# A change to a kernel

A Trainium2 kernel in Tile. Each change is traced through the code before it is run; then its result is given, and at the end why.

## The inputs

From the reference program:

~~~python
D_MODEL = 2048
BATCH = 1
SEQ = 256
DEPTH = 1
N_MIXERS = 3
N_HEADS = 16
HEAD_DIM = D_MODEL // N_HEADS
D_FF = 4 * D_MODEL
CONV_WIDTH = 31
MOBA_BLOCK = 256
MOBA_TOPK = 3
MOBA_Q_CHUNK = 16
FOX_Q_BLOCK = 128
NORM_EPS = 1e-6
NEG_INF = -1e30
LAYER_MIXERS = tuple(i % N_MIXERS for i in range(DEPTH))
N_CONV = LAYER_MIXERS.count(0)
N_MOBA = LAYER_MIXERS.count(1)
N_FOX = LAYER_MIXERS.count(2)
HEAD_DIM_2 = 128
N_HEADS_A = D_MODEL // 256
N_KV_A = max(1, N_HEADS_A // 4)
N_HEADS_B = D_MODEL // 256
GRID_W = 64
NA_ROWS = 8
NA_COLS = 16
Q_BLOCK = 128
ROPE_THETA = 10000.0
ROPE_AXIS_DIM = HEAD_DIM_2 // 2
D_FF_2 = -(-(8 * D_MODEL) // (3 * 256)) * 256
IN_SPLITS = (
    N_HEADS_A * HEAD_DIM_2,
    N_KV_A * HEAD_DIM_2,
    N_KV_A * HEAD_DIM_2,
    N_HEADS_B * HEAD_DIM_2,
    N_HEADS_B * HEAD_DIM_2,
    N_HEADS_B * HEAD_DIM_2,
    D_MODEL,
    D_MODEL,
)
D_IN = sum(IN_SPLITS)
_drawn_inputs = setup_inputs
def setup_inputs(seed=0):
    out = dict(first_inputs(seed))
    for name, value in second_inputs(seed + 1).items():
        if name != "x":
            out[name + "_2"] = value
    return out
def setup_inputs(seed=0):
    import zlib
    import numpy as np
    out = dict(_drawn_inputs(seed))
    spreads = {}
    factors = {'norm1_g': 4.596,
     'norm2_g': 3.33,
     'conv_b_in': 4.764,
     'conv_ln_g': 4.229,
     'conv_ln_b': 4.739,
     'conv_b_out': 2.927,
     'b_ada_2': 5.749,
     'norm1_w_2': 8.0,
     'q_norm_w_2': 8.0,
     'k_norm_w_2': 8.0,
     'nat_rpb_2': 51.242,
     'norm2_w_2': 6.909,
     'conv_dw_b': 3.667}
    for name, (base, spread) in spreads.items():
        noise = np.random.default_rng([zlib.crc32(name.encode()), seed]).standard_normal(out[name].shape)
        drawn = base * np.exp(spread * noise) if base else spread * noise
        out[name] = jnp.asarray(drawn.astype(out[name].dtype))
    for name, factor in factors.items():
        out[name] = (out[name] * factor).astype(out[name].dtype)
    return out
~~~

## The kernel

This version passes the check below. Parts that the changes do not touch are left out, as marked.

~~~python
import math
from contextlib import ExitStack, contextmanager
import numpy as np
import concourse.bass as bass
import concourse.tile as tile
from concourse import mybir
F32 = mybir.dt.float32
F32R = mybir.dt.float32r
AF = mybir.ActivationFunctionType
ALU = mybir.AluOpType
AX = mybir.AxisListType
P = 128
D = 2048
KB = D // P
S = 256
HD = 128
GRID_W = 64
NA_ROWS = 8
NA_COLS = 16
CONV_W = 31
D_FF = 8192
D_FF2 = 5632
EPS = 1e-6
SCALE = HD ** -0.5
FF_GROUPS = (16, 14, 14)
AHEAD = 1
CONV_PACE = 1.1
LN_STEPS = 6
WOUT_PACE = 1.2
MLP_PACE = 0.64
MERGE_PACE = 1.5
FFN_PACE = 0.18
QKV_PACE = 0.3
EARLY = 6
SLICES = 8
NATIVE = (8, 11, 14)
PE_CONV = (4, 10, 14, 15)
POOL_CONV = (1, 3, 5, 7, 9, 12)
NPROD = 8
NU = 7
PAD = 4
TAPS = 8
POOL_TAPS = 8
LAG = 2
RING = 6
QKV_ORDER = [8, 9, 10, 11, *range(8)] + [b + i for i in range(8) for b in (12, 20, 28)]
_VEC = [
    ("c", 16), ("c_2", 16), ("norm1_g", 16), ("norm2_g", 16), ("mod_b", 96),
    ("conv_b_in", 32), ("conv_dw_b", 16), ("conv_ln_g", 16), ("conv_ln_b", 16),
    ("conv_b_out", 16), ("norm1_w_2", 16), ("norm2_w_2", 16), ("b_ada_2", 96),
    ("final_w_2", 16), ("q_norm_w_2", 1), ("k_norm_w_2", 1), ("conv_dw_w", 16 * CONV_W),
    ("conv_pe_w", 32 * len(PE_CONV)),
]
VOFF = {}
# ... lines 55 to 58 left out
NVEC = _o
C_ID, C_COS, C_SIN, C_ROT, C_FLIP, C_MASK, C_REP, NCONST = 0, 128, 384, 640, 768, 896, 960, 992
class Builder:
    def __init__(self, ctx, tc, a):
        self.tc, self.nc, self.a = tc, tc.nc, a
        pool = lambda n, b, **k: ctx.enter_context(tc.tile_pool(name=n, bufs=b, **k))
        self.big = pool("big", 1)
        self.wp = pool("wp", 4)
        self.sp = pool("sp", 4)
        self.tp = pool("tp", 8)
        self.ps = pool("ps", 5, space=bass.MemoryType.PSUM)
        self.n = 0
        self.jobs = []
        self.rate = self.due = 0.0
        self.stages = []
        self.between = None
        self.plan, self.ahead = self.weights(), []
    @contextmanager
    def in_order(self):
        block = self.nc.cur_bb.bb.instructions
        n = len(block)
        yield
        last = {}
        for i in block[n:]:
            if i.engine in last:
                self.tc.add_manual_dep(
                    i, last[i.engine],
                    mybir.DependencyInfo(mybir.DependencyClass.NoSync, mybir.DependencyReason.DATA),
                    reason="in_order")
            last[i.engine] = i.name
    def nm(self, s):
        self.n += 1
        return f"{s}_{self.n}"
    def t1(self, w=S):
        return self.tp.tile([P, w], F32, tag="t1", name=self.nm("t1"))
    def t2(self):
        return self.tp.tile([P, 2, S], F32, tag="t2", bufs=2, name=self.nm("t2"))
    def small(self, w=16):
        return self.tp.tile([P, w], F32, tag="sm", bufs=4, name=self.nm("sm"))
    def keep(self, shape, name):
        return self.big.tile(shape, F32, tag=name, name=name)
    def mmps(self):
        return self.ps.tile([P, 2 * S], F32, tag="mm", name=self.nm("mm"))
    def aux(self):
        return self.ps.tile([P, 2 * S], F32, tag="aux", bufs=3, name=self.nm("aux"))
    def vec(self, name, i=0, n=1):
        o = VOFF[name] + i
        return self.vecs[:, o:o + n]
    def split(self, hi, lo, src):
        self.nc.scalar.copy(hi, src)
        self.nc.vector.tensor_tensor(out=lo, in0=src, in1=hi, op=ALU.subtract)
    def weights(self):
        a = self.a
        out = []
        for j in range(EARLY, 16):
            out += [(a["conv_in"][16 + j], 16, j not in NATIVE), (a["conv_in"][j], 16)]
        out += [(a["conv_out"][j], 16) for j in range(16)]
        for g in range(4):
            out += [(a["w1"][g * 16 + j], 16) for j in range(16)]
            out += [(a["w2"][j][:, g * D:(g + 1) * D], 16) for j in range(16)]
        out += [(a["win"][b], 16) for b in QKV_ORDER]
        out += [(a["win"][b], 16) for b in (36, 52)]
        for j in range(16):
            if j < 15:
                out += [(a["win"][b + j + 1], 16) for b in (36, 52)]
            out.append((a["oab"][j], 16))
        out += [(a["wout"][j], 16) for j in range(16)]
        f0 = 0
        for n in FF_GROUPS:
            out += [((a["wg"] if j % 2 == 0 else a["wu"])[f0 + j // 2], 16) for j in range(2 * n)]
            out += [(a["wd"][j][:, f0 * P:(f0 + n) * P], n) for j in range(16)]
            f0 += n
        return out
    def take(self):
        while self.plan and len(self.ahead) <= AHEAD:
            self.ahead.append(self.load_w(*self.plan.pop(0)))
        return self.ahead.pop(0)
    def load_w(self, src, nk=16, parted=True):
        w = self.wp.tile([P, nk, P], F32, tag="wf", name=self.nm("wf"))
        self.nc.sync.dma_start(out=w, in_=src.rearrange("p (k c) -> p k c", c=P))
        if not parted:
            return w
        parts = []
        for k0 in range(0, nk, 8):
            n = min(8, nk - k0)
            wh = self.sp.tile([P, n, P], F32R, tag="wh", name=self.nm("wh"))
            wl = self.sp.tile([P, n, P], F32R, tag="wl", name=self.nm("wl"))
            self.nc.scalar.copy(wh, w[:, k0:k0 + n, :])
            if self.between:
                self.between()
            self.nc.vector.tensor_tensor(out=wl, in0=w[:, k0:k0 + n, :], in1=wh, op=ALU.subtract)
            parts.append((wh, wl))
        return parts
    def mm(self, ps, w, k, x, first, last):
        wh, wl = w[k // 8]
        h, l = wh[:, k % 8, :], wl[:, k % 8, :]
        for i, (a, b) in enumerate(((h, 0), (h, 1), (l, 0))):
            self.nc.tensor.matmul(ps, lhsT=a, rhs=x[:, b], start=(first and i == 0), stop=(last and i == 2))
    def mm_group(self, ws, x, ks, xs=None):
        xs = xs or ks
        pss = [self.mmps()[:, :S] for _ in ws]
        for i, (k, kx) in enumerate(zip(ks, xs)):
            for ps, w in zip(pss, ws):
                self.mm(ps, w, k, x[:, kx], i == 0, i == len(ks) - 1)
        return pss
    def linear(self, n, x, nk, evict, step=None, lead=3):
        j = 0
        while j < n:
            g = lead if j == 0 else 1
            g = min(g, n - j)
            ws = [self.take() for i in range(g)]
            pss = self.mm_group(ws, x, list(range(nk)))
            for i in range(g):
                evict(j + i, pss[i])
                if step:
                    step()
            j += g
    def mod_part(self, src, part, cvec, bias, out):
        nc = self.nc
        H = D // 2
        red = self.small()
        for half in range(2):
            acc = self.wp.tile([P, H], F32, tag="acc", bufs=1, name=self.nm("acc"))
            c0 = part * D + half * H
            for k in range(0, KB, 2):
                w = self.wp.tile([P, 2, H], F32, tag="wf", name=self.nm("wm"))
                nc.sync.dma_start(out=w, in_=src[k * P:(k + 2) * P, c0:c0 + H].rearrange("(k p) c -> p k c", p=P))
                for i in range(2):
                    if k + i == 0:
                        nc.vector.tensor_scalar_mul(acc, w[:, 0], cvec[:, 0:1])
                    else:
                        nc.vector.scalar_tensor_tensor(out=acc, in0=w[:, i], scalar=cvec[:, k + i:k + i + 1], in1=acc,
                                                       op0=ALU.mult, op1=ALU.add)
                yield
            for g in range(2):
                tr = self.aux()
                for j in range(4):
                    nc.tensor.transpose(tr[:, j * P:(j + 1) * P], acc[:, (4 * g + j) * P:(4 * g + j + 1) * P],
                                        self.ident)
                nc.vector.tensor_reduce(out=red[:, 8 * half + 4 * g:8 * half + 4 * g + 4],
                                        in_=tr.rearrange("p (j k) -> p j k", k=P), op=ALU.add, axis=AX.X)
        nc.vector.tensor_add(out=out, in0=red, in1=bias)
        yield
    def mod_part_pe(self, src, part, cpad, bias, out):
        nc = self.nc
        row = self.aux()
        for k in range(KB):
            w = self.wp.tile([P, D], F32, tag="wf", name=self.nm("wm"))
            nc.sync.dma_start(out=w, in_=src[k * P:(k + 1) * P, part * D:(part + 1) * D])
            for j in range(4):
                nc.tensor.matmul(row[32 * j:32 * j + 32, :], lhsT=cpad[:, k], rhs=w[:, j * 512:(j + 1) * 512],
                                 start=(k == 0), stop=(k == KB - 1), skip_group_check=True)
            yield
        rows = self.t2().rearrange("p a t -> p (a t)")
        nc.scalar.copy(rows, row)
        tr = self.aux()
        for b in range(4):
            nc.tensor.transpose(tr[:, b * P:(b + 1) * P], rows[:, b * P:(b + 1) * P], self.ident)
        nc.vector.tensor_tensor(out=out.rearrange("p (j b) -> p j b", j=4),
                                in0=tr.rearrange("p (b j c) -> p j b c", b=4, j=4)[:, :, :, 0],
                                in1=bias.rearrange("p (j b) -> p j b", j=4), op=ALU.add)
        yield
    def run(self, gen):
        for _ in gen:
            pass
    def pace(self, rate, wait=0):
        self.rate, self.due = rate, -wait * rate
    def step(self, n=None):
        self.due += self.rate if n is None else n
        while self.due >= 1 and self.jobs:
            self.due -= 1
            while self.jobs:
                try:
                    next(self.jobs[0])
                    break
                except StopIteration:
                    self.jobs.pop(0)
        if not self.jobs:
            self.due = 0.0
    def flush(self):
        while self.jobs:
            self.step(1)
    def advance(self):
        for g in list(self.stages):
            try:
                next(g)
            except StopIteration:
                self.stages.remove(g)
    def rstd(self, ps, out=None):
        nc = self.nc
        v, y, t = self.t1(), self.t1(), self.t1()
        nc.scalar.activation(y, ps, AF.Abs_reciprocal_sqrt, bias=self.eps)
        nc.vector.tensor_scalar_add(v, ps, EPS)
        nc.vector.tensor_tensor(out=t, in0=y, in1=y, op=ALU.mult)
        nc.vector.scalar_tensor_tensor(out=t, in0=t, scalar=-0.5, in1=v, op0=ALU.mult, op1=ALU.mult)
        r = self.t1() if out is None else out
        nc.vector.scalar_tensor_tensor(out=r, in0=t, scalar=1.5, in1=y, op0=ALU.add, op1=ALU.mult)
        return r
    def warm_rsqrt(self, src):
        d = self.small(1)
        self.nc.scalar.activation(d, src, AF.Abs_reciprocal_sqrt, scale=0.0, bias=self.eps)
    def square_sum(self, ps, src, j):
        nc = self.nc
        if j == 0:
            self.sqs = self.tp.tile([P, S], F32, tag="sqs", bufs=1, name=self.nm("sqs"))
            nc.scalar.activation(self.sqs, src, AF.Square)
            return
        sq = self.t1()
        nc.scalar.activation(sq, src, AF.Square)
        if j < KB - 1:
            nc.vector.tensor_tensor(out=self.sqs, in0=self.sqs, in1=sq, op=ALU.add)
        if j == KB - 2:
            nc.tensor.matmul(ps, lhsT=self.ones_d, rhs=self.sqs, start=True, stop=False)
        if j == KB - 1:
            nc.tensor.matmul(ps, lhsT=self.ones_d, rhs=sq, start=False, stop=True)
    def sq_into(self, ps, src, first, last, ones=None):
        sq = self.t1()
        self.nc.scalar.activation(sq, src, AF.Square)
        self.nc.tensor.matmul(ps, lhsT=self.ones_d if ones is None else ones, rhs=sq, start=first, stop=last)
    def norm_to(self, dst, ps, a, b):
        nc = self.nc
        r = self.rstd(ps)
        for kb in range(KB):
            h = self.t1()
            nc.vector.scalar_tensor_tensor(out=h, in0=self.x[:, kb], scalar=a[:, kb:kb + 1], in1=r,
                                           op0=ALU.mult, op1=ALU.mult)
            nc.scalar.activation(dst[:, kb, 0], h, AF.Identity, bias=b[:, kb:kb + 1])
            nc.vector.scalar_tensor_tensor(out=dst[:, kb, 1], in0=h, scalar=b[:, kb:kb + 1], in1=dst[:, kb, 0],
                                           op0=ALU.add, op1=ALU.subtract)
    def gain(self, name, sc, g):
        t = self.keep([P, 16], name)
        self.nc.vector.scalar_tensor_tensor(out=t, in0=sc, scalar=1.0, in1=g, op0=ALU.add, op1=ALU.mult)
        return t
    def actHL(self, tag):
        t = self.big.tile([P, KB * 2 * S + 64], F32R, tag=tag, name=self.nm(tag))
        return t[:, 4:4 + KB * 2 * S].rearrange("p (k a t) -> p k a t", a=2, t=S)
    def head_norm_rope(self, q, w):
        nc = self.nc
        ps = self.aux()
        self.sq_into(ps[:, :S], q, True, True, ones=self.ones_h)
        r = self.rstd(ps[:, :S])
        nc.vector.scalar_tensor_tensor(out=q, in0=q, scalar=w, in1=r, op0=ALU.mult, op1=ALU.mult)
        yield
        yield
        rot = self.aux()
        nc.tensor.matmul(rot[:, :S], lhsT=self.rot, rhs=q, start=True, stop=True)
        ta, tb = self.t1(), self.t1()
        nc.vector.tensor_tensor(out=ta, in0=q, in1=self.cos, op=ALU.mult)
        nc.vector.tensor_tensor(out=tb, in0=rot[:, :S], in1=self.sin, op=ALU.mult)
        nc.vector.tensor_tensor(out=q, in0=ta, in1=tb, op=ALU.add)
    def tokens_first(self, v, out):
        nc = self.nc
        tr = self.aux()
        for kb in range(2):
            nc.tensor.transpose(tr[:, kb * P:(kb + 1) * P], v[:, kb * P:(kb + 1) * P], self.ident)
        nc.scalar.copy(out, tr[:, :S])
    def attend(self, q, k, v, dst, bias=None):
        nc = self.nc
        sc = self.aux()
        for b in range(2):
            nc.tensor.matmul(sc[:, b * S:(b + 1) * S], lhsT=q[:, b * P:(b + 1) * P], rhs=k,
                             start=(b == 0), stop=(b == 1), skip_group_check=True)
        p = self.t2()
        m, l = self.small(2), self.small(2)
        if bias is None:
            src = sc.rearrange("p (b k) -> p b k", b=2)
            scale = SCALE
        else:
            src = p
            scale = 1.0
            for b in range(2):
                nc.vector.scalar_tensor_tensor(out=p[:, b], in0=sc[:, b * S:(b + 1) * S], scalar=SCALE, in1=bias[b],
                                               op0=ALU.mult, op1=ALU.add)
        nc.vector.tensor_reduce(out=m, in_=src, op=ALU.max, axis=AX.X)
        nc.vector.tensor_scalar_mul(m, m, -scale)
        for b in range(2):
# ... lines 335 to 342 left out
        for kb in range(2):
# ... lines 344 to 349 left out
        for kb in range(2):
            nc.tensor.matmul(o[:, :S], lhsT=v[:, kb * P:(kb + 1) * P], rhs=pt[:, kb], start=(kb == 0), stop=(kb == 1))
        self.split(dst[:, 0], dst[:, 1], o[:, :S])
    def build(self):
# ... lines 354 to 369 left out
        self.eps = self.keep([P, 1], "eps")
        nc.vector.memset(self.eps, EPS)
        self.ones_h = self.keep([P, P], "ones_h")
# ... lines 373 to 376 left out
        mod = lambda b, i: mods[:, b * 96 + i * 16:b * 96 + (i + 1) * 16]
# ... lines 378 to 384 left out
        def mod_job_pe(i):
            return self.mod_part_pe(a["mod_w"], i - 2, cpad, self.vec("mod_b", i * 16, 16), mod(0, i))
        def mod_job(b, i):
            return self.mod_part(a["mod_w"] if b == 0 else a["w_ada"], i if b else i - 2, sc[:, b * 16:(b + 1) * 16],
                                 self.vec("mod_b" if b == 0 else "b_ada_2", i * 16, 16), mod(b, i))
        SH1, SC1, G1, SH2, SC2, G2 = range(6)
        front = self.big.tile([P, 2 * KB * S], F32, tag="uHL", name="front")
# ... lines 392 to 394 left out
        slots = self.big.tile([P, 4, D], F32, tag="m", name="slots")
        ring = [slots[:, n] for n in range(4)]
        ring += [front[:, KB * S + n * D:KB * S + (n + 1) * D] for n in range(RING - 4)]
        KS = KB // SLICES
        W = KS * P
        def load_mod(n):
            if n < 4 * SLICES:
                nc.sync.dma_start(out=ring[n % RING], in_=a["mod_a"][n // 4, n % 4])
        def load_early(s):
            out = []
            for c0, n in ((0, 8), (8, 4)):
                w = self.wp.tile([P, n * W], F32, tag="wf", name=self.nm("we"))
                nc.sync.dma_start(out=w, in_=a["cin0"][s][:, c0 * W:(c0 + n) * W])
                out += [w[:, q * W:(q + 4) * W] for q in range(0, n, 4)]
            return out
        def mod_slice(s):
            row = self.aux()
            for g in range(4):
                for i in range(4):
                    nc.tensor.matmul(row[32 * i:32 * i + 32, :], lhsT=cpad[:, 4 * g + i],
                                     rhs=ring[(4 * s + g) % RING][:, i * 512:(i + 1) * 512], start=(g == 0),
                                     stop=(g == 3), skip_group_check=True)
                load_mod(4 * s + g + RING)
            rows = self.t2().rearrange("p a t -> p (a t)")
            nc.scalar.copy(rows, row)
            return rows
        def scaled(s):
            for kb in range(s * KS, (s + 1) * KS):
                nc.vector.tensor_tensor(out=xn[:, kb], in0=x[:, kb], in1=r, op=ALU.mult)
        def h_slice(s, rows):
            tr = self.aux()
            for b in range(4):
                nc.tensor.matmul(tr[:, b:b + 1], lhsT=rows[:, b * P:(b + 1) * P], rhs=sel, start=(b == 0),
                                 stop=(b == 3), skip_group_check=True)
            k0 = s * KS
            scl, shf, av = mod(0, SC1)[:, k0:k0 + KS], mod(0, SH1)[:, k0:k0 + KS], a1[:, k0:k0 + KS]
            nc.vector.tensor_tensor(out=scl, in0=tr[:, :KS], in1=self.vec("mod_b", SC1 * 16 + k0, KS), op=ALU.add)
            nc.vector.scalar_tensor_tensor(out=av, in0=scl, scalar=1.0, in1=self.vec("norm1_g", k0, KS),
                                           op0=ALU.add, op1=ALU.mult)
            nc.vector.tensor_tensor(out=shf, in0=tr[:, KS:2 * KS], in1=self.vec("mod_b", SH1 * 16 + k0, KS),
                                    op=ALU.add)
            for kb in range(k0, k0 + KS):
                nc.scalar.activation(xn[:, kb], xn[:, kb], AF.Identity, scale=a1[:, kb:kb + 1],
                                     bias=mod(0, SH1)[:, kb:kb + 1])
                self.split(h[:, kb, 0], h[:, kb, 1], xn[:, kb])
        def split_early(w):
            wh = self.sp.tile([P, 4, KS, P], F32R, tag="wh", name=self.nm("wh"))
            wl = self.sp.tile([P, 4, KS, P], F32R, tag="wl", name=self.nm("wl"))
            self.split(wh.rearrange("p c k n -> p (c k n)"), wl.rearrange("p c k n -> p (c k n)"), w)
            return wh, wl
        def early(s, q, part, cs=range(4)):
            wh, wl = part
            for c in cs:
                i, half = divmod(4 * q + c, 2)
                dst = pairs[i][:, half * S:(half + 1) * S]
                for kk in range(KS):
                    k = s * KS + kk
                    for n, (w, b) in enumerate(((wh, 0), (wh, 1), (wl, 0))):
                        nc.tensor.matmul(dst, lhsT=w[:, c, kk], rhs=h[:, k, b],
                                         start=(k == 0 and n == 0 and half == 0),
                                         stop=(k == KB - 1 and n == 2 and half == 1), skip_group_check=True)
        pairs = [self.mmps() for i in range(EARLY - 1)] + [self.aux()]
        for n in range(4):
            load_mod(n)
        we = load_early(0)
        nc.sync.dma_start(out=const[:, :late_c], in_=a["const"][:, :late_c])
        we1 = load_early(1)
        for n in range(4, RING):
            load_mod(n)
        st = self.aux()
        for kb in range(KB):
            self.square_sum(st[:, :S], x[:, kb], kb)
        r = self.rstd(st[:, :S], out=self.tp.tile([P, S], F32, tag="rs", bufs=1, name="rs"))
        scaled(0)
        rows = mod_slice(0)
        parts = [split_early(we[0])]
        h_slice(0, rows)
        parts += [split_early(we[1]), split_early(we[2])]
        scaled(1)
        wait = []
        queues = {"dve": [], "pool": [], "pe": []}
        live = {}
        clock = [0]
        late, summed = [], []
        def into_mean(now):
            for due, i in [t for t in late if t[0] <= now]:
                late.remove((due, i))
                nc.tensor.matmul(mean[:, :S], lhsT=self.ones_d, rhs=co[:, i], start=not summed,
                                 stop=(len(summed) == KB - 1))
                summed.append(i)
        def tap(i, j):
            return self.vec("conv_dw_w", i * CONV_W + j)
        def done(i):
            late.append((clock[0] + LAG, i))
            del live[i % NU]
        def conv_pe(i, u):
            n = PE_CONV.index(i)
            wd, rep = wdiag[:, n % 2], reps[:, n % 2]
            wt = self.vec("conv_pe_w", 32 * n, 32)
            nc.vector.tensor_tensor(out=wd.rearrange("p (g c) -> p g c", c=32),
                                    in0=const[:, C_REP:C_REP + 32].unsqueeze(1).to_broadcast([P, 32, 32]),
                                    in1=wt.unsqueeze(2).to_broadcast([P, 32, 32]), op=ALU.mult)
            yield
            for gg in range(0, 4, 2):
                ps = self.mmps()
                for g in (gg, gg + 1):
                    for j in range(4):
                        nc.tensor.matmul(ps[32 * j:32 * j + 32, (g - gg) * S:(g - gg + 1) * S],
                                         lhsT=self.ident[:, 32 * g:32 * g + 32], rhs=u[:, PAD - j:PAD - j + S],
                                         start=(g == gg), stop=(g == gg + 1), skip_group_check=True)
                nc.scalar.copy(rep[:, gg * S:(gg + 2) * S], ps)
            yield
            acc = self.mmps()
            for q in range(8):
                for g in range(4):
                    w = wd[:, (8 * g + q) * 32:(8 * g + q + 1) * 32]
                    nc.tensor.matmul(acc[32 * g:32 * g + 32, 4 * q:S], lhsT=w,
                                     rhs=rep[:, g * S:(g + 1) * S - 4 * q], start=(q == 0), stop=(q == 7),
                                     skip_group_check=True)
            nc.scalar.activation(co[:, i], acc[:, :S], AF.Identity, bias=self.vec("conv_dw_b", i))
            done(i)
            yield
        def conv_pool(i, u):
            dst = co[:, i]
            nc.scalar.activation(dst, u[:, PAD:], AF.Identity, scale=tap(i, CONV_W - 1),
                                 bias=self.vec("conv_dw_b", i))
            for j in range(CONV_W - 2, -1, -1):
                s = CONV_W - 1 - j
                pr = prods[:, j % NPROD, :S - s]
                nc.scalar.activation(pr, u[:, PAD:PAD + S - s], AF.Identity, scale=tap(i, j))
                nc.gpsimd.tensor_tensor(out=dst[:, s:], in0=dst[:, s:], in1=pr, op=ALU.add)
                if j == 0:
                    done(i)
                yield
        def conv_dve(i, u):
            acc = self.mmps()[:, :S]
            nc.vector.tensor_scalar_mul(acc, u[:, PAD:], tap(i, CONV_W - 1))
            for j in range(CONV_W - 2, -1, -1):
                s = CONV_W - 1 - j
                nc.vector.scalar_tensor_tensor(out=acc[:, s:], in0=u[:, PAD:PAD + S - s], scalar=tap(i, j),
                                               in1=acc[:, s:], op0=ALU.mult, op1=ALU.add)
                if j == 0:
                    nc.scalar.activation(co[:, i], acc, AF.Identity, bias=self.vec("conv_dw_b", i))
                    done(i)
                yield
        def taps(**n):
            for name, count in n.items():
                q = queues[name]
                while q and count:
                    try:
                        next(q[0])
                        count -= 1
                    except StopIteration:
                        q.pop(0)
        def glu(i, a_ps, sg):
            while i % NU in live:
                taps(**{live[i % NU]: 1})
            u = us[:, i % NU]
            nc.vector.scalar_tensor_tensor(out=u[:, PAD:], in0=a_ps, scalar=self.vec("conv_b_in", i), in1=sg,
                                           op0=ALU.add, op1=ALU.mult)
            kind = "pe" if i in PE_CONV else "pool" if i in POOL_CONV else "dve"
            live[i % NU] = kind
            queues[kind].append({"pe": conv_pe, "pool": conv_pool, "dve": conv_dve}[kind](i, u))
        def early_glu(i):
            sg = self.t1()
            nc.scalar.activation(sg, pairs[i][:, :S], AF.Sigmoid, bias=self.vec("conv_b_in", i + 16))
            glu(i, pairs[i][:, S:], sg)
        for s in range(SLICES):
# ... lines 563 to 580 left out
            else:
                room = self.big.tile([P, KB * S + NU * (PAD + S) + 8 * S], F32, tag="m", name="room")
# ... lines 583 to 603 left out
        def turn():
            clock[0] += 1
            self.step()
            taps(dve=TAPS - 4, pool=POOL_TAPS, pe=1)
            into_mean(clock[0])
        for i in range(EARLY, KB):
# ... lines 610 to 617 left out
            turn()
            nc.scalar.activation(sg, ps[:, :S], AF.Sigmoid, bias=self.vec("conv_b_in", i + 16))
            ps = self.mm_group([w], h, range(KB))[0]
            if i < KB - 1:
                w = self.take()
            turn()
            glu(i, ps[:, :S], sg)
        self.between = None
        while any(queues.values()):
            clock[0] += 1
# ... lines 628 to 631 left out
        while len(self.jobs) > 2:
            self.step(1)
        var = self.aux()
        mn = self.t1()
        nc.scalar.copy(mn, mean[:, :S])
        for kb in range(KB):
            (nc.gpsimd if kb % 8 in (2, 5, 7) else nc.vector).tensor_tensor(
                out=co[:, kb], in0=co[:, kb], in1=mn, op=ALU.subtract)
            self.sq_into(var[:, :S], co[:, kb], kb == 0, kb == KB - 1)
            if kb % 2:
                self.step(LN_STEPS / 8)
        r = self.rstd(var[:, :S])
        pinned.close()
        self.pace(WOUT_PACE)
        s = self.actHL("uHL")
        for kb in range(KB):
            nc.vector.tensor_tensor(out=co[:, kb], in0=co[:, kb], in1=r, op=ALU.mult)
            t = self.t1()
            nc.scalar.activation(t, co[:, kb], AF.Silu, scale=self.vec("conv_ln_g", kb),
                                 bias=self.vec("conv_ln_b", kb))
            self.split(s[:, kb, 0], s[:, kb, 1], t)
        def residual(j, ps, g, stat, part=None):
            src = x[:, j]
            if part is not None:
                src = part[:, j]
                nc.vector.scalar_tensor_tensor(out=src, in0=src, scalar=g[:, j:j + 1], in1=x[:, j],
                                               op0=ALU.mult, op1=ALU.add)
            nc.vector.scalar_tensor_tensor(out=x[:, j], in0=ps, scalar=g[:, j:j + 1], in1=src,
                                           op0=ALU.mult, op1=ALU.add)
            self.square_sum(stat, x[:, j], j)
        def partial(j, ps, part, first):
            if first:
                nc.scalar.copy(part[:, j], ps)
            else:
                nc.vector.tensor_tensor(out=part[:, j], in0=part[:, j], in1=ps, op=ALU.add)
        g1 = self.keep([P, 36], "g1")[:, :16]
        nc.vector.tensor_scalar_add(g1, mod(0, G1), 1.0)
        st = self.aux()
        for j in range(16):
            ps = self.mm_group([self.take()], s, range(KB))[0]
            t = self.t1()
            nc.scalar.activation(t, ps[:, :S], AF.Identity, bias=self.vec("conv_b_out", j))
            nc.vector.scalar_tensor_tensor(out=x[:, j], in0=t, scalar=g1[:, j:j + 1], in1=x[:, j],
                                           op0=ALU.mult, op1=ALU.add)
            self.square_sum(st[:, :S], x[:, j], j)
            self.step()
        self.flush()
        a2 = self.gain("a2", mod(0, SC2), self.vec("norm2_g", 0, 16))
        h = self.actHL("hHL")
        self.norm_to(h, st[:, :S], a2, mod(0, SH2))
        self.flush()
        self.jobs = [mod_job(0, G2)] + [mod_job(1, i) for i in (SC1, SH1, G1)]
        self.pace(MLP_PACE, 4)
        g2 = self.keep([P, 16], "g2")
        st = self.aux()
        ya = self.big.tile([P, KB, S], F32, tag="m", name="ya1")
        for g in range(4):
            u = self.actHL("uHL")
            def ev_up(j, ps, u=u):
                r, v = self.t1(), self.t1()
                nc.scalar.activation(r, ps, AF.Relu)
                nc.scalar.activation(v, r, AF.Square)
                self.split(u[:, j, 0], u[:, j, 1], v)
            self.linear(16, h, KB, ev_up, step=self.step,
                        lead=3 if g == 0 else 1)
            if g < 3:
                self.linear(16, u, KB, lambda j, ps, g=g: partial(j, ps, ya, g == 0), step=self.step, lead=1)
            else:
                self.flush()
                nc.vector.tensor_scalar_add(g2, mod(0, G2), 1.0)
                self.linear(16, u, KB, lambda j, ps: residual(j, ps, g2, st[:, :S], ya), lead=1)
        self.flush()
        a3 = self.gain("a3", mod(1, SC1), self.vec("norm1_w_2", 0, 16))
        h = self.actHL("hHL")
        self.norm_to(h, st[:, :S], a3, mod(1, SH1))
        NB = 8 * 6 * GRID_W
        att = self.big.tile([P, NB + 19 * S], F32, tag="m", name="att")
        bias = att[:, :NB].rearrange("p (h i c) -> p h i c", h=8, i=6)
        rows = att[:, NB:].rearrange("p (n t) -> p n t", t=S)
        kv, qg, vr = rows[:, 0:4], rows[:, 4:12], rows[:, 16:19]
        qk = rows[:, 12:16].rearrange("p (i n) t -> p i n t", n=2)
        rpb = a["rpb"]
        def build_bias():
            for hh in range(8):
                raw = self.t2().rearrange("p a t -> p (a t)")[:, :6 * GRID_W]
                for rl in range(2):
                    src = bass.AP(tensor=rpb.tensor, offset=(hh * 15 + 5 - rl) * 127, ap=[[1, 64], [127, 6], [1, 64]])
                    nc.sync.dma_start(out=raw[rl * 64:(rl + 1) * 64].rearrange("p (i c) -> p i c", i=6), in_=src)
                yield
                ps = self.aux()
                nc.tensor.matmul(ps[:, :6 * GRID_W], lhsT=self.flip, rhs=raw, start=True, stop=True)
                nc.vector.tensor_tensor(out=bias[:, hh], in0=ps[:, :6 * GRID_W].rearrange("p (i c) -> p i c", i=6),
                                        in1=mask.unsqueeze(1).to_broadcast([P, 6, GRID_W]), op=ALU.add)
        y = self.actHL("uHL")
        self.stages = [build_bias()]
        def value(t, out):
            self.tokens_first(t, out)
            yield
        def gqa(i):
            yield from self.attend(qg[:, i], kv[:, i // 4], kv[:, 2 + i // 4], y[:, i])
        def nat(t, i):
            v = vr[:, i % 3]
            self.tokens_first(t, v)
            bb = bias[:, i].rearrange("p i c -> p (i c)")
            yield from self.attend(qk[:, i % 2, 0], qk[:, i % 2, 1], v, y[:, 8 + i],
                                   bias=(bb[:, 2 * GRID_W:6 * GRID_W], bb[:, :4 * GRID_W]))
        def ev_qkv(j, ps):
            blk = QKV_ORDER[j]
            new = None
            if blk < 10:
                t = qg[:, blk] if blk < 8 else kv[:, blk - 8]
                nc.scalar.copy(t, ps)
                new = self.head_norm_rope(t, self.vec("q_norm_w_2" if blk < 8 else "k_norm_w_2"))
            elif blk < 12:
                t = self.t1()
                nc.scalar.copy(t, ps)
                new = value(t, kv[:, blk - 8])
            elif blk < 28:
                n, i = (blk - 12) // 8, (blk - 12) % 8
                nc.scalar.copy(qk[:, i % 2, n], ps)
                if n:
                    new = gqa(i)
            else:
                t = self.t1()
                nc.scalar.copy(t, ps)
                new = nat(t, blk - 28)
            self.advance()
            if new is not None:
                self.stages.append(new)
        self.jobs = [mod_job(1, SC2), mod_job(1, SH2)]
        self.pace(QKV_PACE)
        self.linear(len(QKV_ORDER), h, KB, ev_qkv, step=self.step)
        m = self.actHL("m")
        def gates(j):
            out = []
            for b in (36 + j, 52 + j):
                g = self.t1()
                nc.scalar.activation(g, self.mm_group([self.take()], h, range(16))[0], AF.Sigmoid)
                out.append(g)
                self.advance()
            return out
        nxt = gates(0)
        for j in range(16):
            sa, sb = nxt
            if j < 15:
                nxt = gates(j + 1)
            while self.stages:
                self.advance()
            w = self.take()
            oa = self.mm_group([w], y, range(8))[0]
            nc.vector.tensor_tensor(out=sa, in0=sa, in1=oa, op=ALU.mult)
            ob = self.mm_group([w], y, range(8, 16))[0]
            nc.vector.tensor_tensor(out=sb, in0=sb, in1=ob, op=ALU.mult)
            nc.vector.tensor_tensor(out=sa, in0=sa, in1=sb, op=ALU.add)
            self.split(m[:, j, 0], m[:, j, 1], sa)
            self.step(MERGE_PACE)
        self.flush()
        self.warm_rsqrt(sb[:, 0:1])
        st = self.aux()
        self.linear(16, m, KB,
                    lambda j, ps: residual(j, ps, mod(1, G1), st[:, :S]), lead=1)
        a4 = self.gain("a4", mod(1, SC2), self.vec("norm2_w_2", 0, 16))
        h = self.actHL("hHL")
        self.norm_to(h, st[:, :S], a4, mod(1, SH2))
        self.jobs = [mod_job(1, G2)]
        self.pace(FFN_PACE, 4)
        st = self.aux()
        ya = self.big.tile([P, KB, S], F32, tag="m", name="ya2")
        f0 = 0
        for gi, n in enumerate(FF_GROUPS):
            u = self.actHL("uHL")
            tmp = {}
            def ev_ff(j, ps, u=u, tmp=tmp):
                if j % 2 == 0:
                    g = self.t1()
                    nc.scalar.activation(g, ps, AF.Silu)
                    tmp[j] = g
                else:
                    g = tmp.pop(j - 1)
                    v = self.t1()
                    nc.vector.tensor_tensor(out=v, in0=ps, in1=g, op=ALU.mult)
                    self.split(u[:, j // 2, 0], u[:, j // 2, 1], v)
            self.linear(2 * n, h, KB, ev_ff,
                        step=self.step, lead=3 if gi == 0 else 1)
            if gi < 2:
                self.linear(16, u, n, lambda j, ps, gi=gi: partial(j, ps, ya, gi == 0), step=self.step, lead=1)
            else:
                self.flush()
                self.warm_rsqrt(u[:, n - 1, 0, 0:1])
                def ev_last(j, ps):
                    residual(j, ps, mod(1, G2), st[:, :S], ya)
                    if j < KB - 1:
                        nc.scalar.activation(ya[:, j], x[:, j], AF.Identity, scale=self.vec("final_w_2", j))
                self.linear(16, u, n, ev_last, lead=1)
            f0 += n
        r = self.rstd(st[:, :S])
        out = a["out"].rearrange("p (k t) -> p k t", t=S)
        k0 = 0
        for n in (4, 4, 4, 2, 2):
            for kb in range(k0, k0 + n):
                if kb < KB - 1:
                    nc.vector.tensor_tensor(out=ya[:, kb], in0=ya[:, kb], in1=r, op=ALU.mult)
                else:
                    nc.vector.scalar_tensor_tensor(out=ya[:, kb], in0=x[:, kb], scalar=self.vec("final_w_2", kb),
                                                   in1=r, op0=ALU.mult, op1=ALU.mult)
            nc.sync.dma_start(out=out[:, k0:k0 + n], in_=ya[:, k0:k0 + n])
            k0 += n
def _constants():
    f = np.float32
    t = np.arange(S)
    inv = (f(10000.0) ** (-np.arange(0, 64, 2, dtype=f) / f(64))).astype(f)
    ang = np.concatenate([(t // GRID_W).astype(f)[:, None] * inv, (t % GRID_W).astype(f)[:, None] * inv], axis=1)
    c = np.zeros((P, NCONST), f)
    c[:, C_COS:C_COS + S] = np.repeat(np.cos(ang).T, 2, axis=0)
    c[:, C_SIN:C_SIN + S] = np.repeat(np.sin(ang).T, 2, axis=0)
    for i in range(HD // 2):
        c[2 * i + 1, C_ROT + 2 * i] = -1.0
        c[2 * i, C_ROT + 2 * i + 1] = 1.0
    for r in range(2):
        for i in range(GRID_W):
            c[r * GRID_W + GRID_W - 1 - i, C_FLIP + r * GRID_W + i] = 1.0
    c[:, C_ID:C_ID + P] = np.eye(P, dtype=f)
    col = np.arange(P) % GRID_W
    cs = np.clip(col - NA_COLS // 2, 0, GRID_W - NA_COLS)[:, None]
    kc = np.arange(GRID_W)[None]
    c[:, C_REP:C_REP + 32] = np.tile(np.eye(32, dtype=f), (4, 1))
    c[:, C_MASK:C_MASK + GRID_W] = np.where((kc >= cs) & (kc < cs + NA_COLS), 0.0, -1e30)
    return c
def _blocks(w):
    k, n = w.shape
    return np.ascontiguousarray(w.reshape(k // P, P, n // P, P).transpose(2, 1, 0, 3)).reshape(n // P, P, k)
def _slices(w):
    n = D // SLICES
    v = w[:, :2 * D].reshape(4, 4, P, 2, SLICES, n)[:, :, :, ::-1]
    return np.ascontiguousarray(v.transpose(4, 0, 2, 1, 3, 5)).reshape(SLICES, 4, P, 8 * n)
def _early(blocks):
    order = [b + i for i in range(EARLY) for b in (KB, 0)]
    v = blocks[order].reshape(2 * EARLY, P, SLICES, KB // SLICES, P)
    return np.ascontiguousarray(v.transpose(2, 1, 0, 3, 4)).reshape(SLICES, P, -1)
def _packed_taps(w, b):
    v = np.pad(w[::-1, b * P:(b + 1) * P], ((0, 1), (0, 0)))
    return np.ascontiguousarray(v.reshape(8, 4, 4, 32).transpose(1, 3, 2, 0)).reshape(P, 32)
def _layout(i):
    i = {k: np.asarray(v) for k, v in i.items()}
    cols = []
    for name, w in _VEC:
# ... lines 878 to 881 left out
        if name == "conv_dw_w":
            v = v[0].reshape(CONV_W, KB, P).transpose(2, 1, 0).reshape(P, -1)
        else:
            v = v.reshape(w, P).T
        cols.append(v)
# ... lines 887 to 906 left out
def kernel(**inputs):
# ... lines 908 to 912 left out
    for name, arr in arrays.items():
        a[name] = nc.dram_tensor(f"in_{name}_dram", arr.shape, mybir.dt.from_np(arr.dtype), kind="ExternalInput").ap()
    a["out"] = nc.dram_tensor("out_0_dram", (P, KB * S), F32, kind="ExternalOutput").ap()
# ... lines 916 to 921 left out
~~~

## The check

Each version is built for the chip and then run in the instruction-level simulator with its race detector on. The run must end, and the outputs must be finite and agree with the reference within bounds. A version can fail by a data race, a semaphore race, a deadlock, NaN or inf, wrong values, a read of memory that it has not written, or a refusal by the build. The simulator fills memory that was never written with NaN and refuses most reads of bytes that still belong to an earlier tile. Tile gives a tile its slot at its first write; tiles of one tag take their slots in the order in which the code first writes them, while other ready work may be reordered; a deadlock over slots is found when the kernel is built.

## Change 1, to the kernel above

~~~diff
--- before.py
+++ after.py
@@ -72,14 +72,17 @@
         self.rate = self.due = 0.0
         self.stages = []
         self.between = None
+        self.held = ExitStack()
         self.plan, self.ahead = self.weights(), []
     @contextmanager
-    def in_order(self):
+    def in_order(self, engine=None):
         block = self.nc.cur_bb.bb.instructions
         n = len(block)
         yield
         last = {}
         for i in block[n:]:
+            if engine is not None and i.engine != engine:
+                continue
             if i.engine in last:
                 self.tc.add_manual_dep(
                     i, last[i.engine],
@@ -161,13 +164,17 @@
             for ps, w in zip(pss, ws):
                 self.mm(ps, w, k, x[:, kx], i == 0, i == len(ks) - 1)
         return pss
-    def linear(self, n, x, nk, evict, step=None, lead=3):
+    def linear(self, n, x, nk, evict, step=None, lead=3, to_norm=False):
         j = 0
         while j < n:
             g = lead if j == 0 else 1
             g = min(g, n - j)
             ws = [self.take() for i in range(g)]
+            if to_norm and j == n - 1:
+                self.held.enter_context(self.in_order(mybir.EngineType.PE))
             pss = self.mm_group(ws, x, list(range(nk)))
+            if j == 0:
+                self.held.close()
             for i in range(g):
                 evict(j + i, pss[i])
                 if step:
@@ -244,11 +251,14 @@
                 next(g)
             except StopIteration:
                 self.stages.remove(g)
-    def rstd(self, ps, out=None):
+    def rstd(self, ps, out=None, eps=True):
         nc = self.nc
-        v, y, t = self.t1(), self.t1(), self.t1()
-        nc.scalar.activation(y, ps, AF.Abs_reciprocal_sqrt, bias=self.eps)
-        nc.vector.tensor_scalar_add(v, ps, EPS)
+        v, y, t = self.t1() if eps else ps, self.t1(), self.t1()
+        if eps:
+            nc.scalar.activation(y, ps, AF.Abs_reciprocal_sqrt, bias=self.eps)
+            nc.vector.tensor_scalar_add(v, ps, EPS)
+        else:
+            nc.scalar.activation(y, ps, AF.Abs_reciprocal_sqrt)
         nc.vector.tensor_tensor(out=t, in0=y, in1=y, op=ALU.mult)
         nc.vector.scalar_tensor_tensor(out=t, in0=t, scalar=-0.5, in1=v, op0=ALU.mult, op1=ALU.mult)
         r = self.t1() if out is None else out
@@ -257,27 +267,36 @@
     def warm_rsqrt(self, src):
         d = self.small(1)
         self.nc.scalar.activation(d, src, AF.Abs_reciprocal_sqrt, scale=0.0, bias=self.eps)
-    def square_sum(self, ps, src, j):
+    def keep_busy(self, ps, n):
+        for _ in range(n):
+            self.nc.tensor.matmul(ps[:, :S], lhsT=self.ones_h, rhs=self.x[:, 0], start=True, stop=True)
+    def square_sum(self, ps, src, j, busy=(2, 4)):
         nc = self.nc
         if j == 0:
             self.sqs = self.tp.tile([P, S], F32, tag="sqs", bufs=1, name=self.nm("sqs"))
             nc.scalar.activation(self.sqs, src, AF.Square)
             return
         sq = self.t1()
-        nc.scalar.activation(sq, src, AF.Square)
         if j < KB - 1:
-            nc.vector.tensor_tensor(out=self.sqs, in0=self.sqs, in1=sq, op=ALU.add)
+            nc.scalar.activation(sq, src, AF.Square)
+            nc.vector.scalar_tensor_tensor(out=self.sqs, in0=self.sqs, scalar=KB * EPS if j == 1 else 0.0, in1=sq,
+                                           op0=ALU.add, op1=ALU.add)
+        else:
+            nc.vector.tensor_tensor(out=sq, in0=src, in1=src, op=ALU.mult)
         if j == KB - 2:
             nc.tensor.matmul(ps, lhsT=self.ones_d, rhs=self.sqs, start=True, stop=False)
         if j == KB - 1:
+            spare = self.mmps() if sum(busy) else None
+            self.keep_busy(spare, busy[0])
             nc.tensor.matmul(ps, lhsT=self.ones_d, rhs=sq, start=False, stop=True)
+            self.keep_busy(spare, busy[1])
     def sq_into(self, ps, src, first, last, ones=None):
         sq = self.t1()
         self.nc.scalar.activation(sq, src, AF.Square)
         self.nc.tensor.matmul(ps, lhsT=self.ones_d if ones is None else ones, rhs=sq, start=first, stop=last)
     def norm_to(self, dst, ps, a, b):
         nc = self.nc
-        r = self.rstd(ps)
+        r = self.rstd(ps, eps=False)
         for kb in range(KB):
             h = self.t1()
             nc.vector.scalar_tensor_tensor(out=h, in0=self.x[:, kb], scalar=a[:, kb:kb + 1], in1=r,
@@ -463,8 +482,8 @@
             load_mod(n)
         st = self.aux()
         for kb in range(KB):
-            self.square_sum(st[:, :S], x[:, kb], kb)
-        r = self.rstd(st[:, :S], out=self.tp.tile([P, S], F32, tag="rs", bufs=1, name="rs"))
+            self.square_sum(st[:, :S], x[:, kb], kb, busy=(0, 0))
+        r = self.rstd(st[:, :S], out=self.tp.tile([P, S], F32, tag="rs", bufs=1, name="rs"), eps=False)
         scaled(0)
         rows = mod_slice(0)
         parts = [split_early(we[0])]
@@ -668,7 +687,10 @@
         nc.vector.tensor_scalar_add(g1, mod(0, G1), 1.0)
         st = self.aux()
         for j in range(16):
-            ps = self.mm_group([self.take()], s, range(KB))[0]
+            w = self.take()
+            if j == KB - 1:
+                self.held.enter_context(self.in_order(mybir.EngineType.PE))
+            ps = self.mm_group([w], s, range(KB))[0]
             t = self.t1()
             nc.scalar.activation(t, ps[:, :S], AF.Identity, bias=self.vec("conv_b_out", j))
             nc.vector.scalar_tensor_tensor(out=x[:, j], in0=t, scalar=g1[:, j:j + 1], in1=x[:, j],
@@ -699,7 +721,7 @@
             else:
                 self.flush()
                 nc.vector.tensor_scalar_add(g2, mod(0, G2), 1.0)
-                self.linear(16, u, KB, lambda j, ps: residual(j, ps, g2, st[:, :S], ya), lead=1)
+                self.linear(16, u, KB, lambda j, ps: residual(j, ps, g2, st[:, :S], ya), lead=1, to_norm=True)
         self.flush()
         a3 = self.gain("a3", mod(1, SC1), self.vec("norm1_w_2", 0, 16))
         h = self.actHL("hHL")
@@ -789,7 +811,7 @@
         self.warm_rsqrt(sb[:, 0:1])
         st = self.aux()
         self.linear(16, m, KB,
-                    lambda j, ps: residual(j, ps, mod(1, G1), st[:, :S]), lead=1)
+                    lambda j, ps: residual(j, ps, mod(1, G1), st[:, :S]), lead=1, to_norm=True)
         a4 = self.gain("a4", mod(1, SC2), self.vec("norm2_w_2", 0, 16))
         h = self.actHL("hHL")
         self.norm_to(h, st[:, :S], a4, mod(1, SH2))
@@ -824,16 +846,16 @@
                         nc.scalar.activation(ya[:, j], x[:, j], AF.Identity, scale=self.vec("final_w_2", j))
                 self.linear(16, u, n, ev_last, lead=1)
             f0 += n
-        r = self.rstd(st[:, :S])
+        r = self.rstd(st[:, :S], eps=False)
         out = a["out"].rearrange("p (k t) -> p k t", t=S)
         k0 = 0
         for n in (4, 4, 4, 2, 2):
-            for kb in range(k0, k0 + n):
-                if kb < KB - 1:
-                    nc.vector.tensor_tensor(out=ya[:, kb], in0=ya[:, kb], in1=r, op=ALU.mult)
-                else:
-                    nc.vector.scalar_tensor_tensor(out=ya[:, kb], in0=x[:, kb], scalar=self.vec("final_w_2", kb),
-                                                   in1=r, op0=ALU.mult, op1=ALU.mult)
+            m = min(n, KB - 1 - k0)
+            nc.vector.tensor_tensor(out=ya[:, k0:k0 + m], in0=ya[:, k0:k0 + m],
+                                    in1=r.unsqueeze(1).to_broadcast([P, m, S]), op=ALU.mult)
+            if m < n:
+                nc.vector.scalar_tensor_tensor(out=ya[:, KB - 1], in0=x[:, KB - 1], scalar=self.vec("final_w_2", KB - 1),
+                                               in1=r, op0=ALU.mult, op1=ALU.mult)
             nc.sync.dma_start(out=out[:, k0:k0 + n], in_=ya[:, k0:k0 + n])
             k0 += n
 def _constants():
~~~

### Trace

1. The diff, in order.
- `__init__` gains `self.held`, an empty `ExitStack`.
- `in_order(engine=None)` can chain one engine only.
- `linear` gains `to_norm`. It enters the PE chain before the last group and closes `held` after any first group.
- `rstd` gains `eps`. With False, `v` is the PSUM view itself, and no EPS is added.
- `keep_busy` issues PE matmuls into a spare tile from `ones_h` and `x[:, 0]`.
- `square_sum` adds `KB * EPS` into `sqs` at j = 1, squares the last block on VectorE, and takes a spare of tag `mm`.
- `norm_to`, the first norm and the final norm use `eps=False`. The first norm has `busy=(0, 0)`.
- The conv_out loop enters the chain at j = 15. Two `linear` calls get `to_norm=True`.
- The output scaling is done per group with a broadcast `r`.

2. Does the folded epsilon have the right size? Every partition of `sqs` gains 16 · 1e-6 = 1.6e-5 once, at j = 1. The reduction with `ones_d` sums 128 partitions. The old code added EPS straight to the result as a mean, so `ones_d` holds 1/2048 (its fill is left out). 128 · 1.6e-5 / 2048 = 1e-6, which is EPS.
- Trips: j = 0 writes `sqs` on ScalarE. j = 1 computes (sqs + 1.6e-5) + sq. A middle trip, j = 7, adds 0.0 and sq. j = 14 adds and then multiplies with `start=True, stop=False`. j = 15 adds the last square with `stop=True`.
- All 16 squares enter once, as before.

3. Does any `eps=False` caller receive a sum without epsilon, or any default caller receive it twice? The callers with False are the first norm, `norm_to` (three of them printed) and the final `rstd`; each reads `st`, filled by `square_sum`. The default callers are the layer norm's `var` and `head_norm_rope`, both filled by `sq_into`, which is unchanged. The split matches exactly.

4. Operands of `rstd` with `v = ps`. The statement `in0=t, scalar=-0.5, in1=v` has `t` in SBUF and `v` in PSUM. The Trainium skill's PSUM page allows a VectorE instruction one PSUM tensor input, and this has one. `y` comes from ScalarE reading the same bank, but the VectorE read depends on `t`, which depends on `y`, so the two reads are ordered by data. The activation omits `bias`, as `AF.Relu` and `AF.Square` calls do. Nothing writes `ps` afterwards: `keep_busy(spare, busy[1])` writes `spare`, a different tile.

5. The last square: `tensor_tensor(out=sq, in0=src, in1=src, op=ALU.mult)`, with `src` = `x[:, 15]`. Both inputs are in SBUF on the same partitions. `sq` is written before the matmul that reads it, and the preceding residual write of `x[:, 15]` is also VectorE work tracked by tile history. The `j < KB - 1` branch writes `sq` in every other trip, so no path reads it unwritten.

6. Is there a bank for `spare`? `ps` has 5 `mm` slots and 3 `aux` slots: 8 banks of 2 KiB, all taken.
- In the first norm, the five `mm` tiles asked for so far belong to `pairs`; `early` first writes them after it, and they are live until the early GLU. There `sum((0, 0))` is 0, so `spare` is None, and `keep_busy(None, 0)` runs no iteration.
- In conv_out at j = 15, the group's own tile has already been read by the Identity activation; it and `spare` make two at most. Next come the three tiles of `lead=3`: five in all even if none were released.
- In the `residual` callers, `ps` is read before `square_sum`. Same count.
- The final call takes the default `(2, 4)`, after every other `mm` tile has had its last read.

7. The open group in `st` while `spare` is written with `start=True`. The PSUM page says such a start clears bits over its own 2 KiB bank and quadrants. `st` is an `aux` tile in another bank, so its partial sum from j = 14 survives. The six writes to `spare` are from one engine, and that page says matmuls start and complete in program order. No one reads `spare`.
- `ones_h` is kept early and is used by `head_norm_rope`; its fill is in a left-out part. `self.x[:, 0]` is the block `norm_to` reads. Later residual writes to it are ordinary WAR pairs, tracked.

8. Does the PE chain close a cycle? Each edge makes a PE instruction follow the previous one in code order. Take conv_out: the chain starts at group 15, runs through `busy`, the `st` matmul, job matmuls and transposes from `step` and the first `flush` call, and ends after the first three-tile group of the MLP.
- A cycle would need an earlier PE instruction waiting on a later one. Data edges point forward. Slot waits point to accessors of earlier tiles, which lie later in code only if more tiles of a tag are live than slots. For `mm` step 6 shows at most five. For `aux`, live are `st` and one job `row` or `tr`, two of three. `t1` now uses one tile fewer in `rstd`, and its 8 slots hold `r` plus rotating `h` tiles.
- `wf` loads and the `acc` tile keep their order. No edge is added to SP, ScalarE or VectorE.

9. Are chains opened and closed in pairs? conv_out's is closed by `linear(16, h, ...)` with g = 0. The last MLP `linear` enters at j = 15; its own j = 0 close has already passed, and the QKV `linear` closes it after three groups. The merge `linear` enters at j = 15 and the first FFN `linear` closes it. A close with nothing held is a no-op, and an `ExitStack` can be entered again after `close()`. Instructions are chained on exit by `block[n:]`, the mechanism already there, filtered on `i.engine`. `mybir.EngineType.PE` is a new name. PE is the engine's internal name.

10. Output scaling. (k0, n, m) is (0,4,4), (4,4,4), (8,4,4), (12,2,2), (14,2,1). The groups cover blocks 0 to 14; block 15 is done separately when m = 1 < n = 2, and lands in `ya[:, 15]`. Shapes are [P, m, 256] on all three operands; `r.unsqueeze(1).to_broadcast` follows the form used on `mask`. `ya[:, 0..14]` was scaled by `ev_last`; each store reads what was just written. Rebinding `m` harms nothing: the activation `m` had its last use in the merge `linear`, and no later closure names it.

11. Weighing. No certain fault appeared. The riskiest new access is `spare` inside the `mm` tag while the chain fixes PE order; the two-tile count at that point, with three more behind it, closes it in five slots. Residual doubt sits in the builder: the enum name, and `unsqueeze` on a whole tile. The forecast is that it builds, finishes and agrees with the reference.

Verdict before the run: it passes the check (chance of passing: 88 in 100).

### Result

The version deadlocked.

~~~text
DeadlockException: Deadlock detected!
Tile wh_518_4716 (needed by I-4718, InstTensorCopy from kernel.py::149) is waiting for a slot of tag 'wh' of pool 'sp' (bufs=4); all of that tag's slots are held by wh_475_4518, wh_477_4522, wh_513_4706, wh_515_4710.
Tile wf_552_5029 (needed by I-5030, InstDMACopy from kernel.py::141) is waiting for a slot of tag 'wf' of pool 'wp' (bufs=4); all of that tag's slots are held by wf_517_4714, wf_522_4724, wf_536_4899, wf_544_4964.
Tile t2_1570_13430 (needed by I-13431, InstDMACopy from kernel.py::741) is waiting for a slot of tag 't2' of pool 'tp' (bufs=2); all of that tag's slots are held by t2_1559_13401, t2_1561_13408.
If the tiles on a line above must be live at the same time, raise bufs= for their tag or give some of them another tag.
  line 938, in kernel: with tile.TileContext(nc) as tc, ExitStack() as ctx:
~~~

## Trying a fix

Tag `wh` has four slots and `load_w` fills two per weight. `wh_475`, `wh_477` are the MLP's first weight and `wh_513`, `wh_515` its second; `wh_518` starts the third. With `lead=3`, `mm_group` puts the weights innermost: the k = 0 products read all three before the first weight's k = 1. The change closes `held` after that group, so the PE chain makes k = 1 follow a product reading `wh_518`, while `wh_518` waits for `wh_475` until k = 7. Unchained, PE can run the first weight ahead. `wf_552` queues behind `wf_517`, `wf_522`, `wf_536`, `wf_544`; the `t2_1570` line is later blocked work. A repair must end the chain before any three-weight group. More slots would cost SBUF; closing in `linear` covers the MLP, QKV and FFN leads at once.

~~~diff
--- before.py
+++ after.py
@@ -173,7 +173,7 @@
             if to_norm and j == n - 1:
                 self.held.enter_context(self.in_order(mybir.EngineType.PE))
-            pss = self.mm_group(ws, x, list(range(nk)))
             if j == 0:
                 self.held.close()
+            pss = self.mm_group(ws, x, list(range(nk)))
             for i in range(g):
                 evict(j + i, pss[i])
~~~

The chain now holds the last one-weight group, the spare products, the `st` product and any job matmuls and transposes. In code order these need at most four `wh` slots: two weights of two tiles. The three-weight group is free to reorder as in the passing version. The `mm` count stays within five. The spare products after `st` are no longer ordered before the next group, but nothing reads them. Some risk remains of a value fault that the deadlock hid. Chance of passing: 90 in 100.

The patched version passed the check.

The run confirms that closing `held` before `mm_group` removes the deadlock; the patched version was not run on a chip. The patch cures the fault. It gives up the fixed PE order between the last spare products and the next group, and inside that group. "A repair must end the chain" is too strong: six slots for both `wh` and `wl`, if SBUF allows, or weights outermost in `mm_group` would also break the cycle.

## Why change 1 failed

Slot release decides the case: an order edge must not make the last read of a tile wait for a tile that needs its slot. The rule comes from the message and from the slot counts and read order in the code. Before the change, Tile could run the first two weights of a group ahead of the third, and only that freedom let the group of three finish.

On a chip. The build stops while the instructions are being ordered, so no program exists and nothing reaches a chip.

The trace in hindsight. Step 8 went wrong. It stated the right test, that a slot wait points forward "only if more tiles of a tag are live than slots", then applied it to `mm`, `aux` and `t1`, passed over `wf` in a phrase, and never applied it to `wh` or `wl`. It noted that the chain ends "after the first three-tile group of the MLP" but counted only that group's PSUM tiles.

The printed lines suffice: `self.sp = pool("sp", 4)`, `for k0 in range(0, nk, 8)`, `ws = [self.take() for i in range(g)]` with g = 3, and the loop order in `mm_group`.

Step 9 traced all three chains into groups of three (MLP, QKV, FFN) and checked only that they open and close in pairs. Its "after three groups" for QKV is also wrong: that close follows the first `mm_group` call, which is one group of three weights. Step 11's choice of riskiest access, settled by the `mm` count, rested on the wrong pool. The patched version moves that one close ahead of the group.

To carry over. When a change pins one engine's instructions to code order, count every tag those instructions read or write, weight operands included. A loop that interleaves more tiles than the tag has slots may have passed only because the scheduler could reorder it.
